# A change to a kernel

A Trainium2 kernel in Tile. Each change is traced through the code before it is run; then its result is given, and at the end why.

## The inputs

From the reference program:

~~~python
D_MODEL = 1024
BATCH = 1
SEQ = 1024
DEPTH = 2
GRID_W = 64
CTX_LEN = 256
A_WIDTH = D_MODEL // 4
A_GROUPS = 4
A_GDIM = A_WIDTH // A_GROUPS
CHUNK = 128
B_HEAD_DIM = 64
B_HEADS = (D_MODEL // 2) // B_HEAD_DIM
B_KV_HEADS = B_HEADS // 4
B_WIDTH = B_HEADS * B_HEAD_DIM
WINDOW = 128
BLOCK = 128
C_V_DIM = 64
C_QK_DIM = C_V_DIM // 2
C_HEADS = (D_MODEL // 4) // C_V_DIM
C_WIDTH = C_HEADS * C_V_DIM
Q_BLOCK = 128
MIX_WIDTH = A_WIDTH + B_WIDTH + C_WIDTH
PROJ_SIZES = (2 * A_WIDTH, B_WIDTH, B_KV_HEADS * B_HEAD_DIM, B_KV_HEADS * B_HEAD_DIM,
              C_HEADS * 2 * C_QK_DIM, C_HEADS * 2 * C_QK_DIM, C_WIDTH)
PROJ_WIDTH = sum(PROJ_SIZES)
D_FF = 256 * ((8 * D_MODEL // 3 + 255) // 256)
CONV_W = 3
ROPE_BASE = 10000.0
EPS = 1e-6
kernel_name = 'hybrid_parallel_heads_diffusion_trunk'
_drawn_inputs = setup_inputs
def setup_inputs(seed: int = 0) -> dict:
    key = jax.random.key(seed)
    ks = jax.random.split(key, 24)
    nrm = jax.random.normal
    f32 = jnp.float32
    L = DEPTH
    D = D_MODEL
    return {
        'x': nrm(ks[0], (BATCH, SEQ, D), f32),
        'c': nrm(ks[1], (BATCH, D), f32),
        'ctx': nrm(ks[2], (BATCH, CTX_LEN, D), f32),
        'c_ctx': nrm(ks[3], (D,), f32),
        'w_ada': nrm(ks[4], (L, D, 6 * D), f32) * (0.25 * D ** -0.5),
        'b_ada': nrm(ks[5], (L, 6 * D), f32) * 0.01,
        'norm1_g': 1.0 + 0.02 * nrm(ks[6], (L, D), f32),
        'norm2_g': 1.0 + 0.02 * nrm(ks[7], (L, D), f32),
        'w_in': nrm(ks[8], (L, D, PROJ_WIDTH), f32) * D ** -0.5,
        'a_ws': nrm(ks[9], (L, A_GROUPS, CHUNK, CHUNK), f32) * CHUNK ** -0.5,
        'a_bs': 1.0 + 0.02 * nrm(ks[10], (L, A_GROUPS, CHUNK), f32),
        'b_qnorm': 1.0 + 0.02 * nrm(ks[11], (L, B_HEAD_DIM), f32),
        'b_knorm': 1.0 + 0.02 * nrm(ks[12], (L, B_HEAD_DIM), f32),
        'b_sink': 0.5 * nrm(ks[13], (L, B_HEADS), f32),
        'c_qnorm': 1.0 + 0.02 * nrm(ks[14], (L, C_QK_DIM), f32),
        'c_knorm': 1.0 + 0.02 * nrm(ks[15], (L, C_QK_DIM), f32),
        'c_lam': 0.1 * nrm(ks[16], (L, 4, C_QK_DIM), f32),
        'c_subln': 1.0 + 0.02 * nrm(ks[17], (L, C_V_DIM), f32),
        'w_out': nrm(ks[18], (L, MIX_WIDTH, D), f32) * MIX_WIDTH ** -0.5,
        'w_up': nrm(ks[19], (L, D, 2 * D_FF), f32) * D ** -0.5,
        'conv_w': nrm(ks[20], (L, CONV_W, 1, 2 * D_FF), f32) * CONV_W ** -0.5,
        'conv_b': 0.01 * nrm(ks[21], (L, 2 * D_FF), f32),
        'w_down': nrm(ks[22], (L, D_FF, D), f32) * D_FF ** -0.5,
    }
def setup_inputs(seed=0):
    import zlib
    import numpy as np
    out = dict(_drawn_inputs(seed))
    spreads = {}
    factors = {'ctx': 3.442,
     'c_ctx': 2.785,
     'b_ada': 4.085,
     'norm1_g': 8.0,
     'norm2_g': 8.0,
     'a_bs': 8.0,
     'b_qnorm': 8.0,
     'b_knorm': 8.0,
     'b_sink': 8.0,
     'c_qnorm': 8.0,
     'c_knorm': 8.0,
     'c_lam': 8.0,
     'c_subln': 64.0,
     'conv_b': 8.0}
    for name, (base, spread) in spreads.items():
        noise = np.random.default_rng([zlib.crc32(name.encode()), seed]).standard_normal(out[name].shape)
        drawn = base * np.exp(spread * noise) if base else spread * noise
        out[name] = __import__('jax').numpy.asarray(drawn.astype(out[name].dtype))
    for name, factor in factors.items():
        out[name] = (out[name] * factor).astype(out[name].dtype)
    return out
~~~

## The kernel

This version passes the check below. Parts that the changes do not touch are left out, as marked.

~~~python
import math
from contextlib import ExitStack
import numpy as np
import concourse.bass as bass
import concourse.tile as tile
from concourse import mybir
from concourse._compat import with_exitstack
F32 = mybir.dt.float32
F32R = mybir.dt.float32r
BF16 = mybir.dt.bfloat16
AF = mybir.ActivationFunctionType
ALU = mybir.AluOpType
AX = mybir.AxisListType
PSUM = bass.MemoryType.PSUM
DRAM = bass.MemoryType.DRAM
HK = (16, 13, 20, 12)
WD = ("dppp", "pdpd", "dppp", "dddd")
NE = ("pd", "d", "pd", "pd", "p")
AD = "mmmmd"
AN = "am"
NF = (4, 4, 4, 4, 3, 3)
NH = (14, 20)
P = 128
D = 1024
KT = D // P
SEQ = 1024
LC = 256
NT = SEQ + LC
NLT = SEQ // P
DEPTH = 2
DFF = 2816
NFF = DFF // P
EPS = 1e-6
NEG = -1.0e30
CK, BK, CQ, BQ = 0, 256, 384, 640
NQK = 1152
KEYS = {"ck": (CK, 256, 32), "bk": (BK, 128, 64), "cq": (CQ, 256, 32), "bq": (BQ, 512, 64)}
TERMS = ((0, 0), (0, 1), (1, 0))
@with_exitstack
def trunk(ctx: ExitStack, tc: tile.TileContext, a: dict):
    nc = tc.nc
    act, dve, pool, pe, sp = nc.scalar, nc.vector, nc.gpsimd, nc.tensor, nc.sync
    def mkpool(name, bufs, side="left", space=None):
        kw = {"space": space} if space is not None else {}
        return tc.alloc_tile_pool(name=name, bufs=bufs, side=side, reuse_waits="tile", **kw)
    const = ctx.enter_context(tc.tile_pool(name="const", bufs=1))
    dram = ctx.enter_context(tc.tile_pool(name="dram", bufs=1, space=DRAM))
    wr = ctx.enter_context(tc.tile_pool(name="wr", bufs=3))
    ws = ctx.enter_context(tc.tile_pool(name="ws", bufs=3))
    sm = ctx.enter_context(tc.tile_pool(name="sm", bufs=4))
    cst = const.tile([P, 2 * P + 8], F32, name="cst")
    sp.dma_start(out=cst, in_=a["k_const"])
# ... lines 53 to 55 left out
    cbf = const.tile([P, 3 * P], BF16, name="cbf")
    ident_bf, mask_l, mask_u = cbf[:, 0:P], cbf[:, P:2 * P], cbf[:, 2 * P:3 * P]
    NR = 42
    cols = const.tile([P, NR], F32, name="cols")
    bcol = const.tile([P, DEPTH, 48], F32, name="bcol")
    mods = const.tile([P, DEPTH, 48, 2], F32, name="mods")
    amod = const.tile([P, DEPTH, 2, KT, 2], F32, name="amod")
    cw = const.tile([P, DEPTH, 4, 2 * NFF], F32, name="cw")
    bsh = const.tile([P, DEPTH, 4], F32, name="bsh")
    sg = const.tile([P, DEPTH], F32, name="sg")
    nsink = const.tile([P, DEPTH, 8], F32, name="nsink")
    nlam = const.tile([P, DEPTH], F32, name="nlam")
    cpad = const.tile([P, KT, 32], F32, name="cpad")
    four = const.tile([P, 32], F32, name="four")
    st = {"wd": 0}
    wb = {"zs": 4, "sq": 3, "kn": 3, "st": 2}
    xh = const.tile([P, KT], F32, name="xh")
    hal = const.tile([P, 2, KT, 2], F32R, name="hal")
    x_s = dram.tile([P, KT, NT], F32, name="x_s")
    qk_s = {(L, cb): dram.tile([2, n, NT], F32, name=f"qk_s{cb}{L}") for L in range(DEPTH)
            for cb, n in ((3, 256), (2, 384), (1, 512))}
    vb_s = [dram.tile([P, NT // P, P], F32, name=f"vb_s{L}") for L in range(DEPTH)]
    vc_s = [dram.tile([P, 4, NT // P, 64], F32, name=f"vc_s{L}") for L in range(DEPTH)]
    o_s = [dram.tile([2, D, NT], F32, name=f"o_s{L}") for L in range(DEPTH)]
    tab_s = {(L, k): dram.tile([NT, 2, KEYS[k][2]], F32, name=f"tab_{k}{L}") for L in range(DEPTH) for k in KEYS}
    E_ = {'p': pool, 'd': dve}
    def bcast_row(ap1, n):
        return ap1.rearrange("(o n) -> o n", o=1).to_broadcast([P, n])
    def sub(eng, lo, src, hi):
        eng.tensor_tensor(out=lo, in0=src, in1=hi.bitcast(F32), op=ALU.subtract)
    def wunit(src, nk, ncol, ws=ws, eng=pool):
        raw = wr.tile([P, nk, ncol], F32, tag="raw", name="raw")
        sp.dma_start(out=raw, in_=src.rearrange("(k p) c -> p k c", p=P))
        hl = ws.tile([P, 2, nk, ncol], F32R, tag="ws", name="wsp")
        act.activation(out=hl[:, 0], in_=raw, func=AF.Copy)
        if eng is pool and nk * ncol > 512:
            for k in range(nk):
                sub(eng, hl[:, 1, k], raw[:, k], hl[:, 0, k])
        else:
            sub(eng, hl[:, 1], raw, hl[:, 0])
        return hl
    def mm3(ps, w, h, nk, stat_w=True, first=True, last=True):
        for k in range(nk):
            for q, (i, j) in enumerate(TERMS):
                s = first and k == 0 and q == 0
                e = last and k == nk - 1 and q == 2
                if stat_w:
                    pe.matmul(ps, w(i, k), h(j, k), start=s, stop=e)
                else:
                    pe.matmul(ps, h(i, k), w(j, k), start=s, stop=e)
    def mod_chunk(L, ch, mkps, mkpt, ev, mkraw):
        ps = mkps()
        for c in range(2):
            for kth in range(2):
                raw = mkraw()
                c0 = ch * 512 + c * 256
                sp.dma_start(out=raw, in_=a["w_ada"][L, kth * 512:kth * 512 + 512, c0:c0 + 256]
                             .rearrange("(k p) c -> p k c", p=P))
                for j in range(4):
                    pe.matmul(ps[32 * j:32 * j + 32, c * 256:c * 256 + 256], cpad[:, 4 * kth + j, :], raw[:, j, :],
                              start=(kth == 0), stop=(kth == 1))
        dve.tensor_copy(ev, ps)
        pt = mkpt()
        for c in range(4):
            pe.transpose(pt[:, c * P:c * P + P], ev[:, c * P:c * P + P], ident)
        md = mods[:, L, ch * 4:ch * 4 + 4, :]
        dve.tensor_reduce(out=md, in_=pt.rearrange("p (c j s) -> p c s j", j=4, s=32)[:, :, 0:2, :], axis=AX.X,
                          op=ALU.add)
        dve.tensor_tensor(out=md, in0=md, in1=bcol[:, L, ch * 4:ch * 4 + 4].unsqueeze(2).to_broadcast([P, 4, 2]),
                          op=ALU.add)
    def mod_wide(L, ch, ns, mkraw, mkacc, mktr):
        acc = [mkacc() for _ in range(ns)]
        for j in range(4):
            raw = mkraw()
            sp.dma_start(out=raw, in_=a["w_ada"][L, j * 256:j * 256 + 256, ch * 512:ch * 512 + 512]
                         .rearrange("(k p) c -> p k c", p=P))
            for k in range(2):
# ... lines 133 to 139 left out
        for s in range(ns):
            tr = mktr()
            dve.transpose(tr, acc[s])
            dve.tensor_reduce(out=st["modr"][:, :, ch, :, s].rearrange("p b m -> p m b"),
                              in_=tr.rearrange("p (m b j) -> p m b j", b=4, j=32), axis=AX.X, op=ALU.add)
    def mod_sum(L, c0, c1, ns, mkps):
        ps = mkps()
        n = (c1 - c0) * 4 * ns
        for b in range(4):
            pe.matmul(ps[32 * b:32 * b + 32, 0:n], four, st["modr"][:, b, c0:c1, :, 0:ns].rearrange("p c m s -> p (c m) s"),
                      start=True, stop=True)
        dve.tensor_tensor(out=mods[:, L, 4 * c0:4 * c1, 0:ns], in0=ps[:, 0:n].rearrange("p (c s) -> p c s", s=ns),
                          in1=bcol[:, L, 4 * c0:4 * c1].unsqueeze(2).to_broadcast([P, 4 * (c1 - c0), ns]), op=ALU.add)
    def mod_scale(L, which):
        g = cols[:, 16 * L + 8 * which:16 * L + 8 * which + 8]
        c0 = 8 + 24 * which
        for s in range(2 - L * which):
            dve.scalar_tensor_tensor(out=amod[:, L, which, :, s], in0=mods[:, L, c0:c0 + 8, s], scalar=1.0,
                                     in1=g, op0=ALU.add, op1=ALU.mult)
    def norm_tile(L, which, src, s, hi, lo, mkps, mkbig, f=None, ss=None, eng=pool, add='a'):
        ms = sm.tile([P, 2], F32, tag="nms", name="nms")
        if ss is None:
            sq = mkbig()
            act.activation(out=sq, in_=src, func=AF.Square)
            red = sm.tile([P, P], F32, tag="red", name="red", bufs=1)
            dve.tensor_reduce(out=red, in_=sq.rearrange("p k t -> p t k"), axis=AX.X, op=ALU.add)
            ps = mkps()
            pe.transpose(ps[:, 0:P], red, ident)
            ss = ms[:, 0:1]
            dve.tensor_reduce(out=ss, in_=ps[:, 0:P], axis=AX.X, op=ALU.add)
        dve.tensor_scalar(out=ms[:, 1:2], in0=ss, scalar1=1.0 / D, scalar2=EPS, op0=ALU.mult, op1=ALU.add)
        rs = sm.tile([P, 1], F32, tag="nrs", name="nrs")
        pool.tensor_tensor(out=rs, in0=ms[:, 1:2], in1=mhalf[:, 0:1], op=ALU.pow)
        dg = sm.tile([P, P], F32, tag="dg", name="dg", bufs=2)
        dve.tensor_scalar(out=dg, in0=ident, scalar1=rs, scalar2=None, op0=ALU.mult)
        bc = mkps()
        pe.matmul(bc[:, 0:P], ones, dg, start=True, stop=True)
        f = mkbig() if f is None else f
        dve.tensor_tensor(out=f, in0=src, in1=bc[:, 0:P].unsqueeze(1).to_broadcast([P, KT, P]), op=ALU.mult)
        for k in range(KT):
            sc, sh = amod[:, L, which, k, s:s + 1], mods[:, L, 24 * which + k, s:s + 1]
            if add == 'd' or (add == 'm' and k % 2):
                dve.tensor_scalar(out=f[:, k], in0=f[:, k], scalar1=sc, scalar2=sh, op0=ALU.mult, op1=ALU.add)
            else:
                act.activation(out=f[:, k], in_=f[:, k], func=AF.Identity, scale=sc, bias=sh)
        act.activation(out=hi, in_=f, func=AF.Copy)
        sub(eng, lo, f, hi)
    def setup_c(ini, ips):
        cc = ini.tile([16, P], F32, name="cc")
        sp.dma_start(out=cc[0:8], in_=a["c"][0].rearrange("(k p) -> k p", p=P))
        sp.dma_start(out=cc[8:16], in_=a["c_ctx"].rearrange("(k p) -> k p", p=P))
        pr = ips()
        pe.transpose(pr[:, :16], cc, ident[:16, :16])
        th = ini.tile([P, 2, 16], F32, name="th")
        dve.tensor_copy(th[:, 0], pr[:, :16])
        act.activation(out=th[:, 1], in_=th[:, 0], func=AF.Tanh, scale=0.5)
        dve.scalar_tensor_tensor(out=th[:, 1], in0=th[:, 1], scalar=1.0, in1=th[:, 0], op0=ALU.add, op1=ALU.mult)
        dve.memset(cpad, 0.0)
        dve.tensor_reduce(out=four, in_=ident.rearrange("p (a i) -> p i a", i=32), axis=AX.X, op=ALU.add)
        for s in range(2):
            dve.tensor_scalar(out=cpad[:, :, s], in0=th[:, 1, 8 * s:8 * s + 8], scalar1=0.5, scalar2=None,
                              op0=ALU.mult)
        brow = ini.tile([96, P], F32, name="brow")
        sp.dma_start(out=brow, in_=a["b_ada"].rearrange("l (m p) -> (l m) p", p=P))
        pb = ips()
        pe.transpose(pb[:, :96], brow, ident[:96, :96])
        dve.tensor_copy(bcol, pb[:, :96].rearrange("p (l m) -> p l m", l=2))
    def setup(ini, ips):
        rows = ini.tile([NR, P], F32, name="rows")
        for L in range(DEPTH):
            sp.dma_start(out=rows[16 * L:16 * L + 8], in_=a["norm1_g"][L].rearrange("(k p) -> k p", p=P))
            sp.dma_start(out=rows[16 * L + 8:16 * L + 16], in_=a["norm2_g"][L].rearrange("(k p) -> k p", p=P))
            sp.dma_start(out=rows[32 + 4 * L:36 + 4 * L], in_=a["a_bs"][L])
            for h in range(2):
                sp.dma_start(out=rows[40 + L:41 + L, 64 * h:64 * h + 64], in_=a["c_subln"][L:L + 1, :])
        pr = ips()
        pe.transpose(pr[:, :NR], rows, ident[:NR, :NR])
        dve.tensor_copy(cols, pr[:, :NR])
    def load_wst(L, p, tag, mkp):
        wsr = p.tile([P, 512], F32, tag=tag, name="wsr", bufs=wb["zs"])
        sp.dma_start(out=wsr.rearrange("p (g q) -> p g q", g=4), in_=a["a_ws"][L].rearrange("g p q -> p g q"))
        pw = mkp()
        for g in range(4):
            pe.transpose(pw[:, g * P:g * P + P], wsr[:, g * P:g * P + P], ident)
        wst = st["wst"] = p.tile([P, 4, P], F32, tag="wst", name="wst", bufs=1)
        dve.tensor_copy(wst, pw.rearrange("p (g q) -> p g q", g=4))
    def setup2(ini, L, mkp):
        if L == 0:
            mk = ini.tile([P, 3 * P], F32, name="mk")
            sp.dma_start(out=mk, in_=a["k_mask"])
            dve.tensor_copy(cbf, mk)
            dve.tensor_scalar(out=bsh, in0=cols[:, 32:40].rearrange("p (l g) -> p l g", l=2), scalar1=0.5,
                              scalar2=None, op0=ALU.mult)
        for nm, d in (("c", 32), ("b", 64)):
            base = ini.tile([P, 2, NT // P, d], F32, tag=f"base{nm}", name="tbase")
            sp.dma_start(out=base, in_=a[f"k_rope_{nm}"].rearrange("(i p) c d -> p c i d", p=P))
            for w in "kq":
                gt = ini.tile([P, 2, d], F32, tag="gt", name="gt", bufs=2)
                sp.dma_start(out=gt[:, 0], in_=bcast_row(a[f"{nm}_{w}norm"][L], d))
                if w == "q":
                    dve.tensor_scalar(out=gt[:, 0], in0=gt[:, 0], scalar1=float(d) ** -0.5, scalar2=None,
                                      op0=ALU.mult)
                gg = gt.rearrange("p c (a b f) -> p c a b f", a=2, b=2)
                for b in range(2):
                    dve.tensor_copy(gg[:, 1, :, b, :], gg[:, 0, :, 1 - b, :])
                tb = ini.tile([P, 2, NT // P, d], F32, tag="tb", name="tb")
                for c in range(2):
                    E_["dp"[L]].tensor_tensor(out=tb[:, c], in0=base[:, c],
                                       in1=gt[:, c].unsqueeze(1).to_broadcast([P, NT // P, d]), op=ALU.mult)
                for c in range(2):
                    sp.dma_start(out=tab_s[L, nm + w][:, c].rearrange("(i p) d -> p i d", p=P), in_=tb[:, c])
        li = 0.8 - 0.6 * math.exp(-0.3 * L)
        dve.tensor_scalar(out=sg[:, L:L + 1], in0=cols[:, 40 + L:41 + L], scalar1=1.0 - li, scalar2=None,
                          op0=ALU.mult)
        snk = ini.tile([P, 8], F32, tag="snk", name="snk")
        sp.dma_start(out=snk, in_=bcast_row(a["b_sink"][L], 8))
        dve.tensor_scalar(out=nsink[:, L, :], in0=snk, scalar1=-1.0, scalar2=None, op0=ALU.mult)
        lp = ini.tile([P, 4, 32], F32, tag="lp", name="lp")
        sp.dma_start(out=lp, in_=bcast_row(a["c_lam"][L].rearrange("m d -> (m d)"), 128)
                     .rearrange("p (m d) -> p m d", m=4))
        pd = ini.tile([P, 2, 32], F32, tag="pd", name="pd")
        dve.tensor_tensor(out=pd, in0=lp[:, 0:4:2, :], in1=lp[:, 1:4:2, :], op=ALU.mult)
        sd = ini.tile([P, 2], F32, tag="sd", name="sd")
        dve.tensor_reduce(out=sd, in_=pd, axis=AX.X, op=ALU.add)
        act.activation(out=sd, in_=sd, func=AF.Exp)
        dve.scalar_tensor_tensor(out=nlam[:, L:L + 1], in0=sd[:, 1:2], scalar=-li, in1=sd[:, 0:1],
                                 op0=ALU.add, op1=ALU.subtract)
        cr = ini.tile([2 * NFF, 4, P], F32, tag="cr", name="cr")
        for j in range(3):
            sp.dma_start(out=cr[:, j, :], in_=a["conv_w"][L, j, 0].rearrange("(f p) -> f p", p=P))
        sp.dma_start(out=cr[:, 3, :], in_=a["conv_b"][L].rearrange("(f p) -> f p", p=P))
        pc = mkp()
        for j in range(4):
            pe.transpose(pc[:, j * 44:j * 44 + 44], cr[:, j, :], ident[:44, :44])
        dve.tensor_copy(cw[:, L], pc[:, :176].rearrange("p (j f) -> p j f", j=4))
        dve.tensor_scalar(out=cw[:, L, :, NFF:], in0=cw[:, L, :, NFF:], scalar1=0.5, scalar2=None, op0=ALU.mult)
    def load_x(i, wk, mkps):
        src = a["x"][0, i * P:i * P + P, :] if i < NLT else a["ctx"][0, (i - NLT) * P:(i - NLT) * P + P, :]
        xin = wk.tile([P, D], F32, tag="xin", name="xin")
        sp.dma_start(out=xin, in_=src)
        xc = wk.tile([P, KT, P], F32, tag="xc", name="xc", bufs=3)
        sq = wk.tile([P, D], F32, tag="nb", name="nb")
        ss = sm.tile([P, 1], F32, tag="xss", name="xss")
        act.activation(out=sq, in_=xin, func=AF.Square, accum_out=ss)
        for g in range(2):
            px = mkps()
            for k in range(4):
                kk = 4 * g + k
                pe.transpose(px[:, k * P:k * P + P], xin[:, kk * P:kk * P + P], ident)
            if g:
                dve.tensor_copy(xc[:, 4:8], px.rearrange("p (k t) -> p k t", k=4))
            else:
                act.activation(out=xc[:, 0:4], in_=px.rearrange("p (k t) -> p k t", k=4), func=AF.Copy)
        sp.dma_start(out=x_s[:, :, i * P:i * P + P], in_=xc)
        return xc, ss
    def reload_x(i, wk):
        xc = wk.tile([P, KT, P], F32, tag="xc", name="xc", bufs=1)
        sp.dma_start(out=xc, in_=x_s[:, :, i * P:i * P + P])
        return xc
    def rms_rope(L, zap, key, ti, wk, kn):
        _, n, d = KEYS[key]
        ns = n // d
        tb = wk.tile([P, 2, 64], F32, tag="tab", name="tab", bufs=2)
        sp.dma_start(out=tb[:, :, :d], in_=tab_s[L, key][ti * P:ti * P + P])
        sq = wk.tile([P, 512], F32, tag="sq", name="sq", bufs=wb["sq"])
        act.activation(out=sq[:, :n], in_=zap, func=AF.Square)
        ss = sm.tile([P, 2, 8], F32, tag="ss", name="ss")
# ... lines 307 to 309 left out
        rs = sm.tile([P, 8], F32, tag="rs", name="rs")
# ... lines 311 to 313 left out
        r2 = wk.tile([P, 512], F32, tag="sq", name="r2", bufs=wb["sq"])
# ... lines 315 to 324 left out
    def to_scratch(src, nct, wk, mkps, store):
        tp = mkps()
        for c in range(nct):
            pe.transpose(tp[:, c * P:c * P + P], src[:, c * P:c * P + P], ident)
        st = wk.tile([P, 2 * 512], F32R, tag="st", name="st", bufs=wb["st"])
        n = nct * P
        act.activation(out=st[:, 0:n], in_=tp[:, :n], func=AF.Copy)
        sub(dve, st[:, n:2 * n], tp[:, :n], st[:, 0:n])
        store(st[:, 0:2 * n].bitcast(F32).rearrange("p (h c t) -> p h c t", h=2, t=P))
    def to_qk(src, nct, L, cb, ti, wk, mkps):
        dst = qk_s[L, cb][:, 0:nct * P, ti * P:ti * P + P]
        def store(st):
            if nct * P == qk_s[L, cb].shape[1]:
                sp.dma_start(out=dst.rearrange("h (c p) t -> p (h c) t", p=P), in_=st.rearrange("p h c t -> p (h c) t"))
            else:
                sp.dma_start(out=dst.rearrange("h p t -> p h t"), in_=st[:, :, 0])
        to_scratch(src, nct, wk, mkps, store)
    def inproj_w(L, cb, wx):
        return [wunit(a["w_in"][L, u * 256:u * 256 + 256, cb * 512:cb * 512 + 512], 2, 512, wx if u == 3 else ws,
                      eng=E_[WD[st["wd"]][u]]) for u in range(4)]
    def inproj(L, cb, tiles, hts, wk, wx, mkz, mkps, ws_=None):
        last = L == DEPTH - 1
        ws_ = ws_ or inproj_w(L, cb, wx)
        for i in tiles:
# ... lines 349 to 352 left out
            zs = wk.tile([P, 512], F32, tag="zs", name="zs", bufs=wb["zs"])
# ... lines 354 to 357 left out
            if cb == 3:
                sp.dma_start(out=vc_s[L][:, :, i, :], in_=z[:, 256:512].rearrange("p (n d) -> p n d", d=64))
                ko = wk.tile([P, 512], F32, tag="kn", name="ko", bufs=wb["kn"])
                rms_rope(L, z[:, 0:256], "ck", i, wk, ko[:, 0:256])
                to_qk(ko, 2, L, 3, i, wk, mkps)
            elif cb == 2:
                sp.dma_start(out=vb_s[L][:, i, :], in_=z[:, 128:256])
                ko = wk.tile([P, 512], F32, tag="kn", name="ko", bufs=wb["kn"])
# ... lines 366 to 371 left out
            elif cb == 1:
                ko = wk.tile([P, 512], F32, tag="kn", name="kn", bufs=wb["kn"])
                rms_rope(L, z, "bq", i, wk, ko)
                to_qk(ko, 4, L, 1, i, wk, mkps)
            else:
                x2 = wk.tile([P, 512], F32, tag="sq", name="x2", bufs=wb["sq"])
# ... lines 378 to 383 left out
                sv_ = wk.tile([P, 512], F32, tag="kn", name="sv_", bufs=wb["kn"])
                act.activation(out=sv_[:, :256], in_=g[:, 256:512], func=AF.Square)
                ss = sm.tile([P, 2, 8], F32, tag="ss", name="ss")
# ... lines 387 to 390 left out
                rs = sm.tile([P, 8], F32, tag="rs", name="rs")
# ... lines 392 to 404 left out
                def store(st):
                    for h in range(2):
                        sp.dma_start(out=o_s[L][h, 0:256, i * P:i * P + P].rearrange("(c p) t -> p c t", p=P),
                                     in_=st[:, h])
                to_scratch(g, 2, wk, mkps, store)
        return ws_
    EW, KB = 642, 3
    def negmax(neg, s_ap, init, acc):
        dve.tensor_scalar(out=neg, in0=s_ap, scalar1=-1.0, scalar2=init, op0=ALU.mult, op1=ALU.min, accum_out=acc)
    def attend(units):
        units[0][0]()
        for i, (_, scores) in enumerate(units):
            if i + 1 < len(units):
                units[i + 1][0]()
            scores()
    def units_b(L, tiles, at, mkS, mkT, mkO):
# ... lines 421 to 430 left out
        def unit(g):
            u = {}
            def load():
                if g == 0:
                    V = both["V"] = at.tile([P, 6, P], F32, tag="V", name="Vb", bufs=1)
                    if nwt:
                        sp.dma_start(out=V[:, 0:nwt], in_=vb_s[L][:, w0:w1])
                    sp.dma_start(out=V[:, nwt:nwt + 2], in_=vb_s[L][:, NLT:NLT + 2])
                K = u["K"] = [at.tile([P, NT], F32R, tag="K", name="Kb", bufs=KB) for _ in range(2)]
                twice = lambda ap: ap.unsqueeze(1).to_broadcast([64, 2, ap.shape[-1]])
                for h in range(2):
                    src = qk_s[L, 2][h, 64 * g:64 * g + 64]
                    if nwt:
                        sp.dma_start(out=K[h][:, 0:cc].bitcast(F32), in_=twice(src[:, w0 * P:w1 * P]))
                    sp.dma_start(out=K[h][:, cc:cc + LC].bitcast(F32), in_=twice(src[:, SEQ:NT]))
                qp = at.tile([P, 4, 2 * P], F32R, tag="q", name="qb", bufs=1)
                t0 = tiles[0] * P
                for gg in range(4):
                    r0 = 256 * g + 64 * gg
                    sp.dma_start(out=qp[:, gg, 0:nq * P].bitcast(F32),
                                 in_=qk_s[L, 1][:, r0:r0 + 64, t0:t0 + nq * P].rearrange("h d t -> d h t"))
                u["q"] = [qp[:, :, ti * P:ti * P + P] for ti in range(nq)]
            def scores():
                K, q = u["K"], u["q"]
                u["dg"] = dgs = [at.tile([P, 4, P], F32, tag="dgb", name="dgb", bufs=2) for _ in tiles]
                lss = [sm.tile([P, 4], F32, tag="ls", name="ls") for _ in tiles]
                for hp in range(2):
                    pp = []
                    for ti, n in enumerate(tiles):
# ... lines 460 to 463 left out
                        pb = at.tile([P, 2, EW], F32, tag="e", name="pb", bufs=4)
# ... lines 465 to 467 left out
                        for j in range(2):
                            hd = 4 * g + 2 * hp + j
                            dve.tensor_copy(pb[:, j, nk:nk + 1], nsink[:, L, hd:hd + 1])
                            nms.append(sm.tile([P, 2], F32, tag="nm", name="nm"))
                        for j in range(2 if nw else 0):
                            hd = 4 * g + 2 * hp + j
                            lhs = q[ti][:, 2 * hp + j, :]
                            S = mkS()
# ... lines 476 to 483 left out
                        S = mkS()
# ... lines 485 to 503 left out
            def outputs(hp, pp):
                V = both["V"]
# ... lines 506 to 509 left out
                for kk in range(max(len(x_[1]) for x_ in info) + 1):
                    tis = [ti for ti in range(nq) if kk < len(info[ti][1])]
                    new = None
                    if tis:
# ... lines 514 to 518 left out
                        PT = at.tile([P, 512], F32, tag="PT", name="PT", bufs=3)
# ... lines 520 to 538 left out
                ob = at.tile([P, 512], F32, tag="PT", name="ob", bufs=3)
                act.activation(out=ob[:np_], in_=po[:np_], func=AF.Copy)
                dve.tensor_tensor(out=ob[:np_], in0=bc[:np_], in1=ob[:np_], op=ALU.mult)
                st = [at.tile([P, 512], F32R, tag="PT", name="stb", bufs=3) for _ in range(2)]
# ... lines 543 to 551 left out
    def units_c(L, hd, groups, at, mkS, mkT, mkO):
# ... lines 553 to 557 left out
        def unit(gi, tiles):
            nq = len(tiles)
            u = {}
            def load():
                if gi == 0:
                    K = head["K"] = [at.tile([P, NT], F32R, tag="K", name="Kc", bufs=KB) for _ in range(2)]
                    for m in range(2):
                        r0 = hd * 64 + 32 * m
                        for r in range(2):
                            sp.dma_start(out=K[m][64 * r:64 * r + 64, :nk].bitcast(F32),
                                         in_=qk_s[L, 3][:, r0:r0 + 32, k0:NT].rearrange("h d t -> d h t"))
                    V = head["V"] = at.tile([P, NT // P, 64], F32, tag="V", name="Vc", bufs=1)
                    sp.dma_start(out=V[:, :nkt], in_=vc_s[L][:, hd, k0 // P:])
                q = u["q"] = at.tile([P, 2, 2 * P], F32R, tag="qc", name="qc", bufs=2)
                t0 = tiles[0] * P
                for m in range(2):
                    r0 = 128 + hd * 64 + 32 * m
                    for r in range(2):
                        src = qk_s[L, 2][r, r0:r0 + 32, t0:t0 + nq * P]
                        sp.dma_start(out=q[64 * r:64 * r + 64, m, :nq * P].bitcast(F32),
                                     in_=src.unsqueeze(1).to_broadcast([32, 2, nq * P]))
            def scores():
                K, q = head["K"], u["q"]
                l1 = u["l1"] = sm.tile([P, 2, 2], F32, tag="l1", name="l1")
                Ps = []
                for ti in range(nq):
                    es = []
                    for m in range(2):
                        nm = sm.tile([P, 3], F32, tag="nmc", name="nmc")
                        e = at.tile([P, 2 * EW], F32, tag="e", name="ec", bufs=4)
                        acc = 3.0e38
                        for c, o in enumerate(range(0, nk, 512)):
                            w_ = min(512, nk - o)
                            S = mkS()
# ... lines 592 to 597 left out
                    rho = sm.tile([P, 2], F32, tag="rho", name="rho")
# ... lines 599 to 605 left out
            def outputs(Ps):
                V = head["V"]
# ... lines 608 to 610 left out
                def pv():
                    q0 = ready.pop(0)
                    nb = min(4, nkt - q0)
                    for b in range(nb):
                        for ti in range(nq):
                            pe.matmul(po[64 * ti:64 * ti + 64, 0:P], V[:, q0 + b, :],
                                      PTs[q0, ti][:, b * P:b * P + P],
                                      start=(q0 + b == 0), stop=(q0 + b == nkt - 1))
                    return nb * 233.0
                for q0, ti in todo:
# ... lines 621 to 624 left out
                    PT = PTs[q0, ti] = at.tile([P, 512], F32, tag="PT", name="PT", bufs=3)
# ... lines 626 to 633 left out
                on = at.tile([P, P], F32, tag="on", name="on")
                act.activation(out=on[:nr], in_=po[:nr, 0:P], func=AF.Copy)
                tail(on)
            def tail(on):
# ... lines 638 to 641 left out
                oq = at.tile([P, P], F32, tag="on", name="oq")
                act.activation(out=oq[:, :nr], in_=tq[:, :nr], func=AF.Copy)
                tq = oq
                o2 = at.tile([P, P], F32, tag="on", name="o2")
                act.activation(out=o2[:, :nr], in_=tq[:, :nr], func=AF.Square)
                ss = sm.tile([P, 2], F32, tag="css", name="css")
                dve.tensor_reduce(out=ss[:, :nq], in_=o2[:, :nr].rearrange("p (s d) -> p s d", d=64), axis=AX.X,
                                  op=ALU.add)
                rl = sm.tile([P, 2], F32, tag="rl", name="rl")
# ... lines 651 to 655 left out
                rs = sm.tile([P, 2], F32, tag="crs", name="crs")
                pool.tensor_tensor(out=rs[:, :nq], in0=ss[:, :nq], in1=mhalf[:, :nq], op=ALU.pow)
                dve.tensor_tensor(out=rs[:, :nq], in0=rs[:, :nq], in1=rl[:, :nq], op=ALU.mult)
                o3 = at.tile([P, P], F32, tag="on", name="o3")
# ... lines 660 to 664 left out
                st = at.tile([P, 2, P], F32R, tag="stc", name="stc", bufs=1)
# ... lines 666 to 673 left out
        return [unit(gi, t) for gi, t in enumerate(groups)]
    def attn_b(L, tiles, at, mkS, mkT, mkO):
        attend(units_b(L, tiles, at, mkS, mkT, mkO))
    def attn_c(L, hd, groups, at, mkS, mkT, mkO):
        attend(units_c(L, hd, groups, at, mkS, mkT, mkO))
    def prep_loads(L, G, p):
        wd = G["W"]
        xg = p.tile([P, KT, wd], F32, tag="xg", name="xg", bufs=1)
        oT = p.tile([P, 2, KT, wd], F32R, tag="h", name="oT", bufs=1)
        def load(k):
            for (xc, n, pieces) in G["op"]:
                for (tok, o, m, s) in pieces:
                    for h in range(2):
                        sp.dma_start(out=oT[:, h, k:k + 2, xc + o:xc + o + m].bitcast(F32),
                                     in_=o_s[L][h, k * P:k * P + 2 * P, tok:tok + m].rearrange("(c p) t -> p c t", p=P))
        return xg, oT, [lambda k=k: load(k) for k in range(0, KT, 2)]
    def prep(L, G, p, mp, pl=None):
# ... lines 691 to 696 left out
        for (xc, n, pieces) in G["op"]:
# ... lines 698 to 706 left out
        hT = p.tile([P, 2, KT, wd], F32R, tag="h", name="h2", bufs=1)
        if G["xh"]:
            dve.tensor_copy(hT[:, :, :, 0:2], hal.bitcast(F32))
        big = lambda: mp.tile([P, KT, P], F32, name="nb", tag="nb", bufs=2)
        for i, (xc, hc, s) in enumerate(G["norm"]):
            norm_tile(L, 1, xg[:, :, xc:xc + P], s, hT[:, 0, :, hc:hc + P], hT[:, 1, :, hc:hc + P], mkU, big,
                      add=AN[L])
        def halo():
            if G["halo"] is not None:
                hc, xc = G["halo"]
                dve.tensor_copy(hal, hT[:, :, :, hc:hc + 2].bitcast(F32))
                dve.tensor_copy(xh, xg[:, :, xc])
        return xg, hT, halo
    GB = 5
    def mlp(L, G, xg, hT, halo, mp, hook=lambda f: None):
# ... lines 722 to 727 left out
        WM = N + (N & 1)
        def up(f):
            t2 = []
            for half in range(2):
# ... lines 732 to 735 left out
                t = mp.tile([P, N + (N & 1)], F32, tag=f"t{half}", name="t")
# ... lines 737 to 751 left out
            th = mp.tile([P, N + (N & 1)], F32, tag="th", name="th", bufs=1)
# ... lines 753 to 755 left out
            g = mp.tile([P, 2, WM], F32R, tag="g", name="g", bufs=GB)
# ... lines 757 to 784 left out
    def finish(L, G, xg, mp):
# ... lines 786 to 790 left out
        for (tok, xc, n) in G["out"]:
            for o in range(0, n, P):
                m = min(P, n - o)
                ot = mp.tile([P, KT, P], F32, name="ot", tag="nb", bufs=2)
# ... lines 795 to 823 left out
    A1 = [[(2, 3), (4, 5)], [(6, 7)]]
    psA = mkpool("psA", 1, "right", PSUM)
    psS = mkpool("psS", 3, "right", PSUM)
    psT = mkpool("psT", 1, "right", PSUM)
    psD = mkpool("psD", 2, "left", PSUM)
    mkS = lambda: psS.tile([P, 512], F32, tag="S", name="S")
    mkT = lambda: psT.tile([P, 512], F32, tag="T", name="T", bufs=2)
    mkU = lambda: psT.tile([P, 512], F32, tag="T", name="U", bufs=2)
    mkO = lambda: psA.tile([P, 512], F32, tag="O", name="O")
    zc = [0, False]
    def mkz():
        zc[0] += 1
        if zc[1] and zc[0] % 2:
            return psS.tile([P, 512], F32, tag="S", name="zS")
        return psD.tile([P, 512], F32, tag="z", name="z")
    def wide(on):
        zc[1] = on
    def norms(L, tiles, hts, hp, nwk, mk, at=None, pre=None, eng='p', add='a'):
        if at is not None:
            big = lambda: at.tile([P, 2 * EW], F32, tag="e", name="nb", bufs=4)[:, :D].rearrange(
                "p (k t) -> p k t", t=P)
        else:
            big = lambda: nwk.tile([P, KT, P], F32, tag="nb", name="nb", bufs=2 - L)
        def load(i):
            if L == 0:
                return load_x(i, nwk, mk)
            if at is None:
                return reload_x(i, nwk), None
            xc = big()
            sp.dma_start(out=xc, in_=x_s[:, :, i * P:i * P + P])
            return xc, None
        ahead = 1 - L
        q = pre or [load(i) for i in tiles[:ahead]]
        ahead = max(ahead, len(q))
        for n, i in enumerate(tiles):
            q += [load(j) for j in tiles[n + ahead:n + ahead + 1]]
            xc, ss = q[n]
            h = hp.tile([P, 2, KT, P], F32R, tag="h", name="h")
            norm_tile(L, 0, xc, int(i >= NLT), h[:, 0], h[:, 1], mk, big, xc, ss, E_[eng[n % len(eng)]], add[n % len(add)])
            hts[i] = h
    nwk = mkpool("nwk0", 2, "left")
    ini2 = mkpool("ini2", 1, "left")
    ini = mkpool("ini", 1, "right")
    setup_c(ini, mkU)
    def modwide(L, ch, ns, p):
        mod_wide(L, ch, ns, lambda: p.tile([P, 2, 512], F32, tag="mraw", name="mraw", bufs=3),
                 lambda: p.tile([P, 512], F32, tag="mev", name="mev", bufs=2),
                 lambda: p.tile([P, 512], F32, tag="mtr", name="mtr"))
    def modset(L, chs, evp, evt, rawp, rawt, rawb, mkps, mkpt):
        for ch in chs:
            mod_chunk(L, ch, mkps, mkpt, evp.tile([P, 512], F32, tag=evt, name="mev", bufs=wb.get(evt, 1)),
                      lambda: rawp.tile([P, 4, 256], F32, tag=rawt, name="mraw", bufs=rawb))
    modset(0, (2,), ini, "mev", ini, "mraw", 16, mkz, mkU)
    pre = [load_x(i, nwk, mkT) for i in (8, 9)]
    modset(0, (3, 0, 1), ini, "mev", ini, "mraw", 16, mkz, mkU)
    setup(ini, mkU)
    mod_scale(0, 0)
    ini.release()
    hp = mkpool("h0", 8, "right")
    wk = mkpool("wk0", 2, "right")
    wx = mkpool("wx0", 1, "right")
    hts = {}
    def ipset(L, tiles, cbs, wk_=None, wx_=None, w=None):
        for cb in cbs:
            wl = inproj(L, cb, tiles, hts, wk_ or wk, wx_ or wx, mkz, mkU, w)
            w = None
        return wl
    al, be = (8, 9, 0, 1, 2), (3, 4, 5, 6, 7)
    norms(0, al, hts, hp, nwk, mkT, pre=pre, eng=NE[0], add=AD[0])
    setup2(ini2, 0, mkU)
    ipset(0, al, (3, 2))
    norms(0, be, hts, hp, nwk, mkT, eng=NE[1], add=AD[1])
    ini2.release()
    nwk.release()
    load_wst(0, wk, "zs", mkU)
    at = mkpool("at0", 2, "left")
    ipset(0, al, (1,))
    for hd in range(4):
        attn_c(0, hd, [(8, 9)], at, mkS, mkT, mkO)
    for t in ((8, 9), (0, 1)):
        attn_b(0, t, at, mkS, mkT, mkO)
    ipset(0, al, (0,))
    st["wd"] = 1
    ipset(0, be, (3, 2))
    for hd in range(4):
        attn_c(0, hd, [(0, 1)], at, mkS, mkT, mkO)
    ipset(0, be, (1,))
    modset(0, range(4, 8), wk, "kn", wr, "raw", 3, mkz, mkU)
    ipset(0, be, (0,))
    modset(0, range(8, 12), wk, "kn", wr, "raw", 3, mkz, mkU)
    mod_scale(0, 1)
    wx.release()
    wk.release()
    hp.release()
    def attn(L, tiles):
        for t in tiles:
            attn_b(L, t, at, mkS, mkT, mkO)
        for hd in range(4):
            attn_c(L, hd, tiles, at, mkS, mkT, mkO)
    def ahead(L, G, p, f, at_f, key):
        if f == at_f - 4:
            st["pl"] = prep_loads(L, G, p)
        if at_f - 4 <= f < at_f:
            st["pl"][2].pop(0)()
        if f == at_f:
            st[key] = prep(L, G, p, M, st["pl"])
    M = mkpool("M0", 2, "right")
    X2 = mkpool("X2", 1, "right")
    X1 = mkpool("X1", 1, "right")
    attn(0, [(2, 3)])
    x1 = prep(0, G0[0], X1, M)
    attn(0, [(4, 5), (6, 7)])
    def hook(f):
        ahead(0, G0[1], X2, f, HK[0], "x2")
# ... lines 938 to 942 left out
    ini = mkpool("mo0", 1, "right")
    modr = lambda: st.update(modr=ini.tile([P, 4, 12, 4, 2], F32, name="modr"))
    modr()
    def hook(f):
        ahead(0, G0[2], X3, f, HK[1], "x3")
        if f in (0, 3, 6, 9):
            modwide(1, f // 3, 2, ini)
    wide(True)
    mlp(0, G0[1], *st["x2"], M, hook)
    finish(0, G0[1], st["x2"][0], M)
    mod_sum(1, 0, 4, 2, mkU)
    ini.release()
    X2.release()
    M.release()
    M = mkpool("M1", 2, "left")
    hp = mkpool("h1", 4, "right")
    nwk = mkpool("nwk1", 2, "right")
    ini = mkpool("mo1", 1, "right")
    modr()
    hts = {}
    al, be = (8, 9, 0, 1), (2, 3, 4, 5, 6, 7)
    def hook(f):
        if f < 8:
            modwide(1, 4 + f, 1, ini)
        if f == 3:
            setup2(ini, 1, mkT)
        if f == NH[0]:
            mod_sum(1, 4, 12, 1, mkU)
            mod_scale(1, 0)
            mod_scale(1, 1)
            ini.release()
            st["wd"] = 2
            wb.update({k: 2 for k in wb})
            st["wk"] = mkpool("wk1", 2, "right")
            st["wx"] = mkpool("wx1", 1, "right")
            norms(1, al, hts, hp, nwk, mkT, eng=NE[2], add=AD[2])
        if f == NH[1]:
            ipset(1, al, (2,), st["wk"], st["wx"])
    mlp(0, G0[2], *st["x3"], M, hook)
    finish(0, G0[2], st["x3"][0], M)
    M.release()
    X3.release()
    wk, wx = st["wk"], st["wx"]
    st["wd"] = 3
    at = mkpool("at1", 2, "left")
# ... lines 988 to 992 left out
    ipset(1, be, (3, 2), w=w)
# ... lines 994 to 1004 left out
    M = mkpool("M2", 2, "right")
# ... lines 1006 to 1016 left out
    def hook(f):
        ahead(1, G1[1], X2, f, HK[2], "x2")
# ... lines 1019 to 1023 left out
    def hook(f):
        ahead(1, G1[2], X3, f, HK[3], "x3")
# ... lines 1026 to 1037 left out
_INS = ['x', 'c', 'ctx', 'c_ctx', 'w_ada', 'b_ada', 'norm1_g', 'norm2_g', 'w_in', 'a_ws', 'a_bs', 'b_qnorm',
        'b_knorm', 'b_sink', 'c_qnorm', 'c_knorm', 'c_lam', 'c_subln', 'w_out', 'w_up', 'conv_w', 'conv_b', 'w_down']
def _rope_table(d):
    rows = SEQ // 64
    row = np.repeat(np.arange(rows, dtype=np.float32), 64)
    col = np.tile(np.arange(64, dtype=np.float32), rows)
    nf = d // 4
    inv = np.float32(10000.0) ** (-np.arange(nf, dtype=np.float32) / np.float32(nf))
    ang = np.stack([row[:, None] * inv, col[:, None] * inv], axis=1).astype(np.float32)
    cos, sin = np.cos(ang), np.sin(ang)
    c = np.concatenate([np.stack([cos, cos], axis=2).reshape(SEQ, d), np.ones((LC, d))])
    s = np.concatenate([np.stack([-sin, sin], axis=2).reshape(SEQ, d), np.zeros((LC, d))])
    return np.ascontiguousarray(np.stack([c, s], axis=1).astype(np.float32))
def _constants():
    k = np.ones((P, 2 * P + 8), np.float32)
    i = np.arange(P)
    k[:, 0:P] = np.eye(P)
    k[:, 2 * P:] = -0.5
    m = np.zeros((P, 3 * P), np.float32)
    m[:, 0:P] = np.eye(P)
    m[:, P:2 * P] = np.where(i[None, :] >= i[:, None], 0.0, NEG)
    m[:, 2 * P:3 * P] = np.where(i[None, :] <= i[:, None], 0.0, NEG)
    return {"k_const": k, "k_mask": m, "k_rope_b": _rope_table(64), "k_rope_c": _rope_table(32)}
def kernel(**inputs):
# ... lines 1062 to 1065 left out
    src = {n: np.ascontiguousarray(inputs[n]) for n in _INS}
    src.update(_constants())
    for n, v in src.items():
        arrays[f"in_{n}_dram"] = v
        aps[n] = nc.dram_tensor(f"in_{n}_dram", v.shape, mybir.dt.from_np(v.dtype), kind="ExternalInput").ap()
    aps["out"] = nc.dram_tensor("out_0_dram", (1, SEQ, D), F32, kind="ExternalOutput").ap()
# ... lines 1072 to 1076 left out
~~~

## The check

Each version is built for the chip and then run in the instruction-level simulator with its race detector on. The run must end, and the outputs must be finite and agree with the reference within bounds. A version can fail by a data race, a semaphore race, a deadlock, NaN or inf, wrong values, a read of memory that it has not written, or a refusal by the build. The simulator fills memory that was never written with NaN and refuses most reads of bytes that still belong to an earlier tile. Tile gives a tile its slot at its first write; tiles of one tag take their slots in the order in which the code first writes them, while other ready work may be reordered; a deadlock over slots is found when the kernel is built.

## Change 1, to the kernel above

~~~diff
--- before.py
+++ after.py
@@ -15,7 +15,7 @@
 DRAM = bass.MemoryType.DRAM
 HK = (16, 13, 20, 12)
 WD = ("dppp", "pdpd", "dppp", "dddd")
-NE = ("pd", "d", "pd", "pd", "p")
+NE = ("dd", "d", "pd", "pd", "p")
 AD = "mmmmd"
 AN = "am"
 NF = (4, 4, 4, 4, 3, 3)
@@ -105,15 +105,13 @@
                     pe.matmul(ps, h(i, k), w(j, k), start=s, stop=e)
     def mod_chunk(L, ch, mkps, mkpt, ev, mkraw):
         ps = mkps()
-        for c in range(2):
-            for kth in range(2):
-                raw = mkraw()
-                c0 = ch * 512 + c * 256
-                sp.dma_start(out=raw, in_=a["w_ada"][L, kth * 512:kth * 512 + 512, c0:c0 + 256]
-                             .rearrange("(k p) c -> p k c", p=P))
-                for j in range(4):
-                    pe.matmul(ps[32 * j:32 * j + 32, c * 256:c * 256 + 256], cpad[:, 4 * kth + j, :], raw[:, j, :],
-                              start=(kth == 0), stop=(kth == 1))
+        for q in range(4):
+            raw = mkraw()
+            sp.dma_start(out=raw, in_=a["w_ada"][L, q * 256:q * 256 + 256, ch * 512:ch * 512 + 512]
+                         .rearrange("(k p) c -> p k c", p=P))
+            for i in range(2):
+                j = 2 * (q % 2) + i
+                pe.matmul(ps[32 * j:32 * j + 32, :], cpad[:, 2 * q + i, :], raw[:, i, :], start=(q < 2), stop=(q >= 2))
         dve.tensor_copy(ev, ps)
         pt = mkpt()
         for c in range(4):
@@ -156,7 +154,7 @@
         for s in range(2 - L * which):
             dve.scalar_tensor_tensor(out=amod[:, L, which, :, s], in0=mods[:, L, c0:c0 + 8, s], scalar=1.0,
                                      in1=g, op0=ALU.add, op1=ALU.mult)
-    def norm_tile(L, which, src, s, hi, lo, mkps, mkbig, f=None, ss=None, eng=pool, add='a'):
+    def norm_front(src, mkps, mkbig, f=None, ss=None):
         ms = sm.tile([P, 2], F32, tag="nms", name="nms")
         if ss is None:
             sq = mkbig()
@@ -176,6 +174,8 @@
         pe.matmul(bc[:, 0:P], ones, dg, start=True, stop=True)
         f = mkbig() if f is None else f
         dve.tensor_tensor(out=f, in0=src, in1=bc[:, 0:P].unsqueeze(1).to_broadcast([P, KT, P]), op=ALU.mult)
+        return f
+    def norm_back(L, which, f, s, hi, lo, eng=pool, add='a'):
         for k in range(KT):
             sc, sh = amod[:, L, which, k, s:s + 1], mods[:, L, 24 * which + k, s:s + 1]
             if add == 'd' or (add == 'm' and k % 2):
@@ -184,6 +184,8 @@
                 act.activation(out=f[:, k], in_=f[:, k], func=AF.Identity, scale=sc, bias=sh)
         act.activation(out=hi, in_=f, func=AF.Copy)
         sub(eng, lo, f, hi)
+    def norm_tile(L, which, src, s, hi, lo, mkps, mkbig, f=None, ss=None, eng=pool, add='a'):
+        norm_back(L, which, norm_front(src, mkps, mkbig, f, ss), s, hi, lo, eng, add)
     def setup_c(ini, ips):
         cc = ini.tile([16, P], F32, name="cc")
         sp.dma_start(out=cc[0:8], in_=a["c"][0].rearrange("(k p) -> k p", p=P))
@@ -264,6 +266,7 @@
         act.activation(out=sd, in_=sd, func=AF.Exp)
         dve.scalar_tensor_tensor(out=nlam[:, L:L + 1], in0=sd[:, 1:2], scalar=-li, in1=sd[:, 0:1],
                                  op0=ALU.add, op1=ALU.subtract)
+    def setup3(ini, L, mkp):
         cr = ini.tile([2 * NFF, 4, P], F32, tag="cr", name="cr")
         for j in range(3):
             sp.dma_start(out=cr[:, j, :], in_=a["conv_w"][L, j, 0].rearrange("(f p) -> f p", p=P))
@@ -823,12 +826,12 @@
                segs=[(0, 386, [(0, 386, 1, 386, 0, 0)])], out=[(639, 0, 385)])]
     A1 = [[(2, 3), (4, 5)], [(6, 7)]]
     psA = mkpool("psA", 1, "right", PSUM)
-    psS = mkpool("psS", 3, "right", PSUM)
+    psS = mkpool("psS", 2, "right", PSUM)
     psT = mkpool("psT", 1, "right", PSUM)
     psD = mkpool("psD", 2, "left", PSUM)
     mkS = lambda: psS.tile([P, 512], F32, tag="S", name="S")
     mkT = lambda: psT.tile([P, 512], F32, tag="T", name="T", bufs=2)
-    mkU = lambda: psT.tile([P, 512], F32, tag="T", name="U", bufs=2)
+    mkU = lambda: psT.tile([P, 512], F32, tag="U", name="U")
     mkO = lambda: psA.tile([P, 512], F32, tag="O", name="O")
     zc = [0, False]
     def mkz():
@@ -854,15 +857,18 @@
             return xc, None
         ahead = 1 - L
         q = pre or [load(i) for i in tiles[:ahead]]
-        ahead = max(ahead, len(q))
+        ahead = 2 if pre else ahead
         for n, i in enumerate(tiles):
-            q += [load(j) for j in tiles[n + ahead:n + ahead + 1]]
+            q += [load(j) for j in tiles[len(q):n + ahead + 1]]
             xc, ss = q[n]
             h = hp.tile([P, 2, KT, P], F32R, tag="h", name="h")
-            norm_tile(L, 0, xc, int(i >= NLT), h[:, 0], h[:, 1], mk, big, xc, ss, E_[eng[n % len(eng)]], add[n % len(add)])
+            if ss != "done":
+                norm_front(xc, mk, big, xc, ss)
+            norm_back(L, 0, xc, int(i >= NLT), h[:, 0], h[:, 1], E_[eng[n % len(eng)]], add[n % len(add)])
             hts[i] = h
     nwk = mkpool("nwk0", 2, "left")
     ini2 = mkpool("ini2", 1, "left")
+    wx = mkpool("wx0", 1, "right")
     ini = mkpool("ini", 1, "right")
     setup_c(ini, mkU)
     def modwide(L, ch, ns, p):
@@ -872,16 +878,21 @@
     def modset(L, chs, evp, evt, rawp, rawt, rawb, mkps, mkpt):
         for ch in chs:
             mod_chunk(L, ch, mkps, mkpt, evp.tile([P, 512], F32, tag=evt, name="mev", bufs=wb.get(evt, 1)),
-                      lambda: rawp.tile([P, 4, 256], F32, tag=rawt, name="mraw", bufs=rawb))
+                      lambda: rawp.tile([P, 2, 512], F32, tag=rawt, name="mraw", bufs=rawb))
     modset(0, (2,), ini, "mev", ini, "mraw", 16, mkz, mkU)
-    pre = [load_x(i, nwk, mkT) for i in (8, 9)]
+    setup(ini, mkU)
+    def load_norm(i):
+        xc, ss = load_x(i, nwk, mkT)
+        norm_front(xc, mkT, None, xc, ss)
+        return xc, "done"
+    pre = [load_norm(i) for i in (8, 9)]
     modset(0, (3, 0, 1), ini, "mev", ini, "mraw", 16, mkz, mkU)
-    setup(ini, mkU)
     mod_scale(0, 0)
+    w3 = inproj_w(0, 3, wx)
+    pre.append(load_norm(0))
     ini.release()
     hp = mkpool("h0", 8, "right")
     wk = mkpool("wk0", 2, "right")
-    wx = mkpool("wx0", 1, "right")
     hts = {}
     def ipset(L, tiles, cbs, wk_=None, wx_=None, w=None):
         for cb in cbs:
@@ -891,7 +902,8 @@
     al, be = (8, 9, 0, 1, 2), (3, 4, 5, 6, 7)
     norms(0, al, hts, hp, nwk, mkT, pre=pre, eng=NE[0], add=AD[0])
     setup2(ini2, 0, mkU)
-    ipset(0, al, (3, 2))
+    ipset(0, al, (3, 2), w=w3)
+    setup3(ini2, 0, mkU)
     norms(0, be, hts, hp, nwk, mkT, eng=NE[1], add=AD[1])
     ini2.release()
     nwk.release()
@@ -912,9 +924,9 @@
     ipset(0, be, (0,))
     modset(0, range(8, 12), wk, "kn", wr, "raw", 3, mkz, mkU)
     mod_scale(0, 1)
-    wx.release()
     wk.release()
     hp.release()
+    wx.release()
     def attn(L, tiles):
         for t in tiles:
             attn_b(L, t, at, mkS, mkT, mkO)
@@ -966,6 +978,7 @@
             modwide(1, 4 + f, 1, ini)
         if f == 3:
             setup2(ini, 1, mkT)
+            setup3(ini, 1, mkT)
         if f == NH[0]:
             mod_sum(1, 4, 12, 1, mkU)
             mod_scale(1, 0)
~~~

### Trace

1. The hunks in order.
- `NE[0]` goes from "pd" to "dd": the `sub` of `norm_back` for the first `norms` call runs on `dve` only.
- `mod_chunk`: four loads of `[P, 2, 512]`, eight full-width matmuls into `ps`, new `start`/`stop`.
- `norm_tile` is split into `norm_front` and `norm_back`, with a wrapper.
- `setup3` takes the conv-weight part (`cr`, `cw`) out of `setup2`.
- `psS` goes from 3 slots to 2; `mkU` gets its own tag "U" with the pool's 1 slot.
- `norms`: new `ahead`, new slice, a "done" marker. `wx0` is created before `ini`.
- `modset` raw shape; `setup` moved up; `load_norm`; `w3 = inproj_w(0, 3, wx)`; a third `pre` entry.
- `ipset(..., w=w3)`, `setup3` calls, and the release order `wk`, `hp`, `wx`.

2. `mod_chunk` by hand. q=0: rows 0:256, k-tiles 0 and 1, j=0,1, `cpad[:, 0]` and `cpad[:, 1]`, start. q=1: k-tiles 2 and 3, j=2,3, start. q=2: k-tiles 4 and 5, j=0,1, accumulate. q=3: k-tiles 6 and 7, j=2,3, accumulate. `raw[:, i, :]` holds k-tile 2q+i, which matches `cpad[:, 2 * q + i, :]`. Does one start clear another group's bits? The Trainium skill, PSUM — Partial Sum Buffer, says a first matmul clears the bank only on the 32-partition quadrants it writes, and that groups in different quadrants are independent. Each quadrant j gets one start and one accumulate over all 512 columns, one bank. The later reduce over j sums all eight k-tiles. The bytes of `raw` stay 2·512·4 = 4096 per partition, so tags "mraw" and "raw" keep their size.

3. PSUM banks. Before: O 1, S 3, T 2, z 2, which is 8. After: O 1, S 2, T 2, U 1, z 2, which is 8 again.

4. One slot for "U": does any place hold two U tiles at once? In `norm_front` called from `prep` with `mkU`, `ps` is last read by `dve.tensor_reduce(out=ss, in_=ps[:, 0:P], ...)`, and `bc` is written by a matmul that needs `dg`, which needs `ss`. The slot is free by then. In `setup_c`, `pr` is drained by `dve.tensor_copy(th[:, 0], ...)` with no need of `pb`. `mod_chunk`'s `pt`, `mod_sum`'s `ps`, `load_wst`'s `pw`, `to_scratch`'s `tp` and `setup3`'s `pc` are each written, read and dropped before the next `mkU()`. The uses of `mkU` in `inproj` are partly left out.

5. Two slots for "S": the printed `scores` loop takes `S = mkS()` per 512-key chunk, with nk up to 1280, so three chunks. Is a chunk's S kept until the last maximum is known? `nm` has 3 columns and `acc` is chained, and `negmax` writes `neg` as a scaled copy; the call lines are left out, as are those of `mlp` under `wide(True)`. No printed line holds three S tiles at once.

6. `load_norm`. `norm_front(xc, mkT, None, xc, ss)` passes `mkbig=None`; it is called only under `ss is None` or `f is None`, and both are given. `norm_front` reads `ss`, `ident`, `ones`, `mhalf` and `src`, none of `amod` or `mods`, so running it before `mod_scale(0, 0)` reads nothing unwritten. It scales `xc` in place after `sp.dma_start(out=x_s[...], in_=xc)` in program order, a write-after-read on one tile that Tile tracks. `ss != "done"` is False for the marker; for an access pattern it is an ordinary comparison of unlike objects, and for `None` it is True.

7. The queue in `norms`. With `al` and `pre` of length 3, ahead=2. n=0: `tiles[3:3]` is empty. n=1: `tiles[3:4]` loads tile 1. n=2: `tiles[4:5]` loads tile 2. n=3 and n=4: `tiles[5:6]`, `tiles[5:7]` are empty. q is (8, 9, 0, 1, 2), matching `tiles`. With `be`, ahead=1 and q starts at length 1: n=0 loads `tiles[1:2]`, n=3 loads `tiles[4:5]`, n=4 nothing. With L=1, ahead=0, q is empty and trip n loads `tiles[n:n+1]`. Each tile is normalised exactly once.

8. Slots of "xc" (3). Tiles 8, 9, 0 fill them. Tile 1 needs tile 8's slot, released after `norm_back` of n=0, which precedes the load in the code. Tile 2 needs tile 9's, released at n=1. `norm_back` writes `h` in `hp`, whose space follows `ini.release()`; the readers of `ini` tiles wait on no `xc`. No cycle forms here.

9. Early weights. `w3` takes three "ws" slots of `ws` (bufs 3) and one in `wx` for u=3; "raw" (3 slots) frees as each `sub` ends. `ipset` uses `w` for cb=3 and sets `w = None`, so cb=2 loads its own once cb=3's matmuls finish, and those read `w` and `h`. Nothing between takes a `ws` slot. `st["wd"]` is 0 at both the old and the new call. The right side stacks `wx`, `ini`, then `hp`, `wk`; releases run `ini`, then `wk`, `hp`, `wx`, last-in first-out.

10. SBUF at the start, per partition. `wx` adds 2·2·512·4 = 8192 bytes while `ini` lives. `ini`: mraw 65,536, mev 2,048, small tiles about 2 KiB. `nwk0`: xin 8,192, xc 12,288, nb 8,192. `ini2`: bases 2,560 and 5,120, tb 5,120, gt 1,024, mk 1,536, cr 2,048, small tiles about 1 KiB. `wr` 12,288, `ws` 24,576, `const` and `sm` about 10 KiB. The total is near 168 KiB, below the roughly 208 KiB that the Trainium skill, SBUF — State Buffer, gives as usable. The later phase holds the same pools as before.

11. `setup`, `setup3`, `NE`. `cols` is now written earlier, still before `mod_scale`. `cw[:, 0]` is written before `ini2.release()` and before layer 0's `mlp`; `cw[:, 1]` directly after `setup2(ini, 1, mkT)`, with the same instructions as before. Layer 0's `pc` takes U after the cb=2 tiles and reads only `cr` and `ident`. `sub` on `dve` reads `xc` and `h`, both SBUF from partition 0, and writes F32R as the 'd' entry of the old "pd" already did.

12. Weighing. No printed line gives a certain fault. The remaining possibility is a build-time slot deadlock from S at 2 or U at 1 in the left-out lines of `scores`, `mlp` or `finish`. The riskiest printed new access is the interleaved accumulation into `ps`, closed by `start=(q < 2)` on four separate quadrants `ps[32 * j:32 * j + 32, :]`. The forecast is that this version passes.

Verdict before the run: it passes the check (chance of passing: 72 in 100).

### Result

The version passed the check. It also gave the right result on a Trainium2 chip.

## Why change 1 passed

A near version deadlocked:

~~~text
DeadlockException: Deadlock detected!
Tile xc_389 (needed by I-398, InstActivation from kernel.py::293) is waiting for a slot of tag 'xc' (without tag= or offset=, a tile's tag is its name) of pool 'nwk0' (bufs=3); all of that tag's slots are held by xc_198, xc_217, xc_363.
Tile T_413 (needed by I-414, InstMatmult from kernel.py::176) is waiting for a slot of tag 'T' (without tag= or offset=, a tile's tag is its name) of pool 'psT' (bufs=2); all of that tag's slots are held by T_393, T_399.
[cut]
~~~

From that version to this one (the hunks that bear on the fault; 4 others are left out):

~~~diff
--- before.py
+++ after.py
@@ -856,10 +858,12 @@
         ahead = 1 - L
         q = pre or [load(i) for i in tiles[:ahead]]
-        ahead = max(ahead, len(q))
+        ahead = 2 if pre else ahead
         for n, i in enumerate(tiles):
-            q += [load(j) for j in tiles[n + ahead:n + ahead + 1]]
+            q += [load(j) for j in tiles[len(q):n + ahead + 1]]
             xc, ss = q[n]
             h = hp.tile([P, 2, KT, P], F32R, tag="h", name="h")
-            norm_tile(L, 0, xc, int(i >= NLT), h[:, 0], h[:, 1], mk, big, xc, ss, E_[eng[n % len(eng)]], add[n % len(add)])
+            if ss != "done":
+                norm_front(xc, mk, big, xc, ss)
+            norm_back(L, 0, xc, int(i >= NLT), h[:, 0], h[:, 1], E_[eng[n % len(eng)]], add[n % len(add)])
             hts[i] = h
     nwk = mkpool("nwk0", 2, "left")
@@ -878,9 +882,13 @@
     modset(0, (2,), ini, "mev", ini, "mraw", 16, mkz, mkU)
     setup(ini, mkU)
-    pre = [load_x(i, nwk, mkT) for i in (8, 9)]
+    def load_norm(i):
+        xc, ss = load_x(i, nwk, mkT)
+        norm_front(xc, mkT, None, xc, ss)
+        return xc, "done"
+    pre = [load_norm(i) for i in (8, 9)]
     modset(0, (3, 0, 1), ini, "mev", ini, "mraw", 16, mkz, mkU)
     mod_scale(0, 0)
     w3 = inproj_w(0, 3, wx)
-    pre.append(load_x(0, nwk, mkT))
+    pre.append(load_norm(0))
     ini.release()
     hp = mkpool("h0", 8, "right")
~~~

The tight place is tag `xc`, with `bufs=3`. Once `pre` holds tiles 8, 9 and 0, all three slots are taken.

In the near version `ahead = max(ahead, len(q))` gave 3, so trip n=0 loaded `tiles[3:4]`, tile 1, before tile 8's `norm_tile`. The activation I-398, likely `out=xc[:, 0:4]`, waited for a fourth slot. T_393 and T_399, likely that load's two `px` tiles, filled both `T` slots and could drain only into xc_389. The matmul I-414, likely tile 8's `bc`, needed a `T` slot, so tile 8 never freed its `xc`.

The rule comes from the check and the message: a tag's tiles take slots in code order and wait while all are held.

In the passing version `ahead = 2 if pre else ahead` with `tiles[len(q):n + ahead + 1]` makes trip 0 load `tiles[3:3]`, nothing. Tile 1 loads after tile 8's `norm_back`. Also, `load_norm` has already used `bc` for tiles 8, 9 and 0, so freeing their slots needs no `T`. Either change alone: not run.

The original kernel had the same `max` line, but its `pre` held two tiles, so `ahead` was 2 and trip 0 loaded only a third `xc`.

The trace in hindsight. Steps 7 and 8 decided it: the slices recount, and for its `xc` slot tile 1 waits only on tile 8's `norm_back`. Step 8 never examined the two `T` slots that `px` and `bc` share, the other half of the near version's cycle. Step 12 ranked the `ps` accumulation as riskiest, while the near run points to `xc`.

Steps 4 and 5 rested on left-out lines; the clean build settles one `U` slot and two `S` slots. Step 6 guessed how `ss != "done"` treats an access pattern. Step 10's total recounts to 172,032 bytes but assumed `wr` and `ws` sizes from printed calls only. Step 11 closed the `dve` `sub` partly on the old code. The pass settles these three.

To carry over. When a Tile change preloads more tiles before a look-ahead loop, count the live tiles of that tag at trip 0 against `bufs`. Then check whether the blocked load holds PSUM slots that the work freeing the oldest tile still needs.
